# A change to a kernel

A Trainium2 kernel in Tile. Each change is traced through the code before it is run; then its result is given, and at the end why.

## The inputs

From the reference program:

~~~python
D_MODEL = 2048
BATCH = 1
SEQ = 256
DEPTH = 1
MEM_LEN = 256
RMS_EPS = 1e-6
A_HEADS = 12
A_HEAD_DIM = 128
A_WIDTH = A_HEADS * A_HEAD_DIM
MOBA_BLOCK = 256
MOBA_TOPK = 3
MOBA_Q_CHUNK = 32
REL_BUCKETS = 32
REL_MAX_DIST = 128
B_HEAD_DIM = 64
B_WIDTH = 1536
B_HEADS = B_WIDTH // B_HEAD_DIM
DECAY_LORA = max(32, int(round(1.8 * math.sqrt(D_MODEL) / 32)) * 32)
AAA_LORA = DECAY_LORA
LNX_EPS = 64e-5
C_HEADS = 4
C_HEAD_DIM = 256
C_WIDTH = C_HEADS * C_HEAD_DIM
N_BRANCHES = 3
IN_SPLITS = (3 * A_WIDTH, A_WIDTH, 3 * B_WIDTH, B_WIDTH, DECAY_LORA, AAA_LORA, C_WIDTH, C_WIDTH, N_BRANCHES * D_MODEL)
IN_WIDTH = sum(IN_SPLITS)
kernel_name = 'hybrid_moba_rwkv7_mem_block'
_first_inputs = setup_inputs
_narrow_inputs = setup_inputs
~~~

The reference program's inputs, by name, type and shape:

~~~text
x: float32 [1, 256, 2048]
mem: float32 [1, 256, 2048]
rel_bias: float32 [32, 12]
norm_g: float32 [1, 2048]
mem_norm_g: float32 [1, 2048]
w_in: float32 [1, 2048, 20672]
rw_mu_r: float32 [1, 1536]
rw_mu_k: float32 [1, 1536]
rw_mu_v: float32 [1, 1536]
rw_mu_w: float32 [1, 96]
rw_mu_a: float32 [1, 96]
rw_w0: float32 [1, 1536]
rw_w_decay2: float32 [1, 96, 1536]
rw_a0: float32 [1, 1536]
rw_w_aaa2: float32 [1, 96, 1536]
rw_k_k: float32 [1, 1536]
rw_k_a: float32 [1, 1536]
rw_r_k: float32 [1, 24, 64]
rw_lnx_w: float32 [1, 1536]
rw_lnx_b: float32 [1, 1536]
w_mem_kv: float32 [1, 2048, 2048]
w_proj_a: float32 [1, 1536, 2048]
w_proj_b: float32 [1, 1536, 2048]
w_proj_c: float32 [1, 1024, 2048]
w_out: float32 [1, 2048, 2048]
final_norm_g: float32 [2048]
~~~

## The kernel

This version passes the check below. Parts that the changes do not touch are left out, as marked.

~~~python
import math
from collections import deque
from contextlib import ExitStack
import numpy as np
import concourse.bass as bass
import concourse.tile as tile
from concourse import mybir
from concourse._compat import with_exitstack
FT = mybir.dt.float32
FR = mybir.dt.float32r
AF = mybir.ActivationFunctionType
OP = mybir.AluOpType
AX = mybir.AxisListType
T = 256
D = 2048
HA = 12
BW = 1536
NG = 6
KC = 4
CW = 256
NEG = -1.0e30
DECAY = -math.exp(-0.5)
def bucket_onehot():
    dist = 255 - np.arange(256)
    nf = np.maximum(dist, 16).astype(np.float32)
    large = 16 + (np.log(nf / np.float32(16)) / np.float32(math.log(8.0)) * np.float32(16)).astype(np.int32)
    b = np.where(dist < 16, dist, np.minimum(large, 31))
    return (np.arange(32)[:, None] == b[None, :]).astype(np.float32)
@with_exitstack
def tile_hybrid(ctx: ExitStack, tc: tile.TileContext, x, mem, rel_bias, norm_g, mem_norm_g, w_in,
# ... lines 31 to 34 left out
    const = ctx.enter_context(tc.tile_pool(name="const", bufs=1))
    big = ctx.enter_context(tc.tile_pool(name="big", bufs=1))
    wp = ctx.enter_context(tc.tile_pool(name="wp", bufs=1))
    stat = ctx.enter_context(tc.tile_pool(name="stat", bufs=2))
    psum = ctx.enter_context(tc.tile_pool(name="psum", bufs=1, space=bass.MemoryType.PSUM))
    dram = ctx.enter_context(tc.tile_pool(name="dram", bufs=1, space=bass.MemoryType.DRAM))
    ctx.enter_context(tc.manual_schedule())
    def ps_main():
        return psum.tile([128, 512], FT, name="pm", bufs=2)
    def ps_side():
        return psum.tile([128, 512], FT, name="psd", bufs=6)
    hT = big.tile([128, 16, 2, 256], FR, name="hT")
    ya = big.tile([128, 12, 256], FT, name="ya")
    yb = big.tile([128, 12, 256], FT, name="yb")
    p0 = ExitStack()
    xp = p0.enter_context(tc.tile_pool(name="xp", bufs=1))
    x_sb = xp.tile([128, 2, D], FT, name="x_sb")
    xv = x[0].rearrange("(t p) d -> p t d", p=128)
    for h in range(2):
        for t in range(2):
            cs = slice(h * D // 2, (h + 1) * D // 2)
            (nc.scalar if t else nc.sync).dma_start(x_sb[:, t, cs], xv[:, t, cs])
    ident = const.tile([128, 128], FT, name="ident")
    pool.memset(ident, 1.0)
    pool.affine_select(ident, ident, pattern=[[1, 128]], compare_op=OP.is_equal, fill=0.0,
                       base=0, channel_multiplier=-1)
    def flat(ap):
        n = 1
        for s in ap.shape:
            n *= s
        return bass.AP(tensor=ap.tensor, offset=ap.offset, ap=[[128, n // 128], [1, 128]])
    PC = {}
    def load_params(which, tag, eng):
        prow = xp.tile([128, 128], FT, name="prow" + tag)
        pool.memset(prow, 0.0)
        r0 = 0
        for nm, ap, n in which:
            if n:
                eng.dma_start(prow[r0:r0 + n, :], flat(ap))
            else:
                eng.dma_start(prow[r0:r0 + 1, 0:96], ap)
                n = 1
            PC[nm] = (tag, r0)
            r0 += n
        return prow
    par = {}
    def turn_params(prow, tag):
        p = ps_side()
        pe.transpose(p[:, 0:128], prow, ident)
        par[tag] = const.tile([128, 128], FT, name="par" + tag)
        dve.tensor_copy(par[tag], p[:, 0:128])
    def pcol(nm, i, n=128):
        tag, c = PC[nm]
        return par[tag][0:n, c + i:c + i + 1]
    prow1 = load_params((("g", norm_g, 16), ("mg", mem_norm_g, 16)), "1", nc.scalar)
    def rsqrt_a(ss, n, scale, eps, tag):
        v = stat.tile([128, n], FT, name="rs_v" + tag)
        dve.tensor_scalar(v, ss, scale, eps, op0=OP.mult, op1=OP.add)
        s = stat.tile([128, n], FT, name="rs_s" + tag)
        act.activation(s, v, AF.Sqrt)
        return v, s
    def rsqrt_b(v, s, n, tag):
        r = stat.tile([128, n], FT, name="rs_r" + tag)
        dve.reciprocal(r, s)
        dve.tensor_tensor(r, v, r, OP.mult)
        dve.tensor_tensor(s, s, r, OP.add)
        dve.tensor_scalar(s, s, 0.5, None, op0=OP.mult)
        dve.reciprocal(r, s)
        return r
    def norm_T(src, g_nm, dst, scr_pool, mid=None):
        ss = stat.tile([128, 2], FT, name="nt_ss")
        sp = stat.tile([128, 2, 2], FT, name="nt_sp")
        H = D // 2
        for h in range(2):
            for t in range(2):
                scr = scr_pool.tile([128, H], FT, name=f"nt_scr{t}")
                q = src[:, t, h * H:(h + 1) * H]
                if t:
                    dve.scalar_tensor_tensor(scr, q, 1.0, q, op0=OP.mult, op1=OP.mult, accum_out=sp[:, t, h:h + 1])
                else:
                    act.activation(scr, q, AF.Square, accum_out=sp[:, t, h:h + 1])
            if not mid:
                yield 1
        dve.tensor_reduce(ss, sp, AX.X, OP.add)
        v, s = rsqrt_a(ss, 2, 1.0 / D, 1e-6, "n")
        rstd = rsqrt_b(v, s, 2, "n")
        for h in range(2):
            cs = slice(h * H, (h + 1) * H)
            act.activation(src[:, 0, cs], src[:, 0, cs], AF.Copy, scale=rstd[:, 0:1])
            dve.tensor_scalar(src[:, 1, cs], src[:, 1, cs], rstd[:, 1:2], None, op0=OP.mult)
        if mid:
            mid()
        yield 1
        for k in range(0, 16, 4):
            ps = []
            for b in range(2):
                p = ps_side()
                pv = p.rearrange("p (a t c) -> p a t c", a=2, t=2)
                for a in range(2):
                    for t in range(2):
                        f = k + 2 * b + a
                        pe.transpose(pv[:, a, t], src[:, t, f * 128:(f + 1) * 128], ident)
                ps.append(p)
            for i in range(4):
                g = pcol(g_nm, k + i)
                q = ps[i // 2][:, (i % 2) * 256:(i % 2) * 256 + 256]
                act.activation(dst[:, k + i, 0], q, AF.Copy, scale=g)
                dve.scalar_tensor_tensor(dst[:, k + i, 1], q, g, dst[:, k + i, 0].bitcast(FT),
                                         op0=OP.mult, op1=OP.subtract)
            yield 1
    def split(dst, src):
        act.activation(dst[:, :, 0], src, AF.Copy)
        dve.tensor_tensor(dst[:, :, 1], src, dst[:, :, 0].bitcast(FT), OP.subtract)
    flags = {}
    lanes = []
    clock = [0]
    def add_lane(gen, rest=0):
        lanes.append([clock[0] + rest, gen])
    def later(rest, fn, *a):
        def g():
            fn(*a)
            yield 1
        add_lane(g(), rest)
    def step_lanes():
        clock[0] += 1
        for ln in list(lanes):
            if ln[0] > clock[0]:
                continue
            try:
                d = next(ln[1])
                ln[0] = clock[0] + (d or 1)
            except StopIteration:
                lanes.remove(ln)
    def force(*keys):
        n = 0
        while not all(k in flags for k in keys):
            step_lanes()
            n += 1
            assert n < 3000, (keys, "stuck")
        if n:
            print("forced", n, keys)
    def drain():
        n = 0
        while lanes:
            step_lanes()
            n += 1
            assert n < 3000, "stuck"
        if n:
            print("drained", n)
    def wait(*keys):
        while not all(k in flags for k in keys):
            yield 1
    class Job:
        def __init__(self, w, c0, n, kt, a, evac, mode="fm", m=128, before=None, pre=None):
            self.w, self.c0, self.n, self.kt, self.a = w, c0, n, kt, a
            self.evac, self.mode, self.m, self.before, self.pre = evac, mode, m, before, pre
    RAWA, SPA = 3, 2
    seq = []
    at = {"dma": 0, "split": 0}
    raws, wts = {}, {}
    def issue_dma():
        i = at["dma"]
        j, c = seq[i]
        r = wp.tile([128, KC, CW], FT, name="raw", bufs=RAWA)
        W = j.w.shape[-1]
        nc.sync.dma_start(r[:, :, 0:j.n], bass.AP(tensor=j.w.tensor, offset=j.w.offset + c * KC * 128 * W + j.c0,
                                                  ap=[[W, 128], [128 * W, KC], [1, j.n]]))
        raws[i] = r
        at["dma"] += 1
    def issue_split():
        i = at["split"]
        j, c = seq[i]
        w = wp.tile([128, KC, 2, CW], FR, name="wt", bufs=SPA + 1)
        r = raws.pop(i)
        act.activation(w[:, :, 0, 0:j.n], r[:, :, 0:j.n], AF.Copy)
        dve.tensor_tensor(w[:, :, 1, 0:j.n], r[:, :, 0:j.n], w[:, :, 0, 0:j.n].bitcast(FT), OP.subtract)
        wts[i] = w
        at["split"] += 1
    def prefetch(i):
        while True:
            if at["dma"] < len(seq) and at["dma"] - at["split"] < RAWA:
                issue_dma()
            elif at["split"] < min(at["dma"], i + SPA + 1):
                issue_split()
            else:
                break
    def issue_mm(i):
        j, c = seq[i]
        if c == 0:
            if j.before:
                j.before()
            j.ps = ps_main()
        if j.pre:
            j.pre(c)
        nch = j.kt // KC
        w = wts.pop(i)
        a = j.a() if callable(j.a) else j.a
        for f in range(2):
            o = j.ps[0:j.m, f * 256:(f + 1) * 256]
            for k in range(KC):
                kt = c * KC + k
                first = c == 0 and k == 0
                last = c == nch - 1 and k == KC - 1
                if j.mode == "fm":
                    wh = w[:, k, 0, f * j.m:(f + 1) * j.m]
                    wl = w[:, k, 1, f * j.m:(f + 1) * j.m]
                    ops = ((wh, a[:, kt, 0]), (wh, a[:, kt, 1]), (wl, a[:, kt, 0]))
                else:
                    ah = a[:, kt, 0, f * 128:(f + 1) * 128]
                    al = a[:, kt, 1, f * 128:(f + 1) * 128]
# ... lines 245 to 251 left out
    def two(p):
        return p.rearrange("p (a t) -> p a t", a=2)
    w_in2, wm2 = w_in[0], w_mem_kv[0]
    QA, KA, VA, ZA = 0, 1536, 3072, 4608
    RB, KB, VB, ZB = 6144, 7680, 9216, 10752
    LW, QC, ZC, GT = 12288, 12480, 13504, 14528
    E = {}
    p1 = ExitStack()
    def open_p1():
        nm = [0]
        rw = p1.enter_context(tc.tile_pool(name="rw", bufs=1))
        E["rw"] = rw
        for k, sh in (("GS", [128, 8, 4, 128]), ("XF", [128, 8, 128]), ("X64", [64, 8, 64]),
                      ("Z16", [128, 8, 32])):
            E[k] = rw.tile(sh, FT, name=k)
        pool.memset(E["GS"][64:128, :, :, 0:64], 0.0)
        for k in ("XF", "X64", "Z16"):
            pool.memset(E[k], 0.0)
        for k, n in (("lw", 97), ("la", 96)):
            E[k] = rw.tile([n, 256], FT, name=k + "_t")
    msk = const.tile([128, 2, 128], FT, name="msk")
    tri = const.tile([128, 130], FT, name="tri")
    ind = const.tile([128, 2], FT, name="ind")
    row16 = const.tile([128, 1], FT, name="row16")
    fd = dram.tile([HA, 128, 385], FT, name="fd")
    def consts_lane():
# ... lines 278 to 280 left out
        rb = xp.tile([32, HA], FT, name="rb")
        oh = xp.tile([32, 256], FT, name="oh")
# ... lines 283 to 296 left out
        fb = xp.tile([HA, 1, 385], FT, name="fb")
# ... lines 298 to 308 left out
    def shift_lerp(dst, ps, mu, done, m=128):
        rw = E["rw"]
        n = len(mu)
        raw = rw.tile([128, 2, 257], FT, name="lraw")
        pool.memset(raw[0:m, 0:n, 0:1], 0.0)
        act.activation(raw[0:m, 0:n, 1:257], ps, AF.Copy)
        d = rw.tile([128, 2, 256], FT, name="ld")
        pool.tensor_tensor(d[0:m, 0:n], raw[0:m, 0:n, 0:256], raw[0:m, 0:n, 1:257], OP.subtract)
        def fin():
            for i in range(n):
                dve.scalar_tensor_tensor(dst[i], d[0:m, i], mu[i], raw[0:m, i, 1:257], op0=OP.mult, op1=OP.add)
            done()
        later(2, fin)
    def lora_evac(ps):
        p0.close()
        open_p1()
        pool.memset(E["lw"][96:97, :], 1.0)
        def done():
            act.activation(E["lw"][0:96], E["lw"][0:96], AF.Tanh)
            flags["lora"] = True
        shift_lerp([E["lw"][0:96], E["la"]], two(ps)[0:96], [pcol("muw", 0, 96), pcol("mua", 0, 96)], done, m=96)
    St = {}
    def rkv_evac(g, nm, mu):
        def f(ps):
            if g:
                force(("rkv_free", g - 1))
            t = E["rw"].tile([128, 2, 256], FT, name=nm)
            St[nm, g] = t
            def done():
                flags[nm, g] = True
            shift_lerp([t[:, 0], t[:, 1]], two(ps), [pcol(mu, 2 * g), pcol(mu, 2 * g + 1)], done)
        return f
    def silu_evac(g, nm, free):
        def f(ps):
            if g:
                force((free, g - 1))
            z = E["rw"].tile([128, 2, 256], FT, name=nm)
            act.activation(z, two(ps), AF.Sigmoid)
            St[nm, g] = z
            def fin():
                dve.tensor_tensor(z, two(ps), z, OP.mult)
                flags[nm, g] = True
            later(1, fin)
        return f
    def keep_evac(nm, g):
        def f(ps):
            if g:
                force(("attn", g - 1))
            t = E["rw"].tile([128, 2, 256], FT, name=nm)
            act.activation(t, two(ps), AF.Copy)
            St[nm, g] = t
            flags[nm, g] = True
        return f
    def pairs_lane(g):
        rw = E["rw"]
        c0 = g * 256
        yield from wait("lora")
        if g:
            yield from wait(("decay_free", g - 1))
        wd = rw.tile([97, 256], FT, name="wd")
        wa = rw.tile([96, 256], FT, name="wa")
# ... lines 370 to 376 left out
        sg = rw.tile([128, 2, 256], FT, name="sg")
        act.activation(sg, two(p), AF.Tanh, scale=0.5)
        yield 1
        dve.tensor_scalar(sg, sg, 0.5, 0.5, op0=OP.mult, op1=OP.add)
        p = ps_side()
        av = rw.tile([128, 2, 256], FT, name="av")
        for q in range(2):
            pe.matmul(p[:, q * 256:(q + 1) * 256], wa[:, q * 128:(q + 1) * 128], E["la"], start=True, stop=True)
        for q in range(2):
            act.activation(av[:, q], p[:, q * 256:(q + 1) * 256], AF.Tanh, scale=0.5,
                           bias=pcol("a0", 2 * g + q))
        yield 1
        dve.tensor_scalar(av, av, 0.5, 0.5, op0=OP.mult, op1=OP.add)
        ep = rw.tile([128, 2, 2, 130], FT, name="ep")
        en = rw.tile([128, 2, 2, 130], FT, name="en")
# ... lines 392 to 398 left out
        yield 1
        yield from wait(("R", g), ("K", g))
        r, k = St.pop(("R", g)), St.pop(("K", g))
        kk = rw.tile([128, 2, 256], FT, name="kk")
        km = rw.tile([128, 2, 256], FT, name="km")
# ... lines 404 to 408 left out
        sq = rw.tile([128, 2, 256], FT, name="sg")
        act.activation(sq, kk, AF.Square)
        AR = rw.tile([128, 2, 2, 2, 128], FT, name="AR", bufs=2)
        tok = rw.tile([128, 2, 4, 128], FT, name="tok", bufs=2)
        nb = rw.tile([128, 2, 2, 2], FT, name="nb", bufs=2)
        bs = rw.tile([128, 2, 2, 2], FT, name="bs", bufs=2)
        esc = rw.tile([128, 2], FT, name="esc", bufs=2)
        def c2(t):
            return t.rearrange("p q (c j) -> p q c j", c=2)
# ... lines 418 to 423 left out
        if g:
            yield from wait(("gram", g - 1))
        yield 1
        Bf = rw.tile([128, 2, 2, 128], FT, name="Bf")
        Kf = rw.tile([128, 2, 2, 128], FT, name="Kf")
# ... lines 429 to 441 left out
        yield 1
        yield from wait(("V", g))
        v = St.pop(("V", g))
        for q in range(2):
# ... lines 446 to 458 left out
    def rw_lane(g, AR, Bf, Kf, tok, nb, bs, esc):
        rw, GS, XF, X64, Z16 = (E[k] for k in ("rw", "GS", "XF", "X64", "Z16"))
        if g:
            yield from wait(("state_free", g - 1))
        units = [(c * 4 + q * 2 + h, c, q, h) for c in range(2) for q in range(2) for h in range(2)]
        for u, c, q, h in units:
# ... lines 465 to 474 left out
            if h:
                yield 1
        flags["gram", g] = True
        d1 = dram.tile([4, 8, 32, 32], FT, name="d1", bufs=2)
        d2 = dram.tile([4, 8, 32, 32], FT, name="d2", bufs=2)
        for d in range(4):
            s = slice(32 * d, 32 * d + 32)
            nc.sync.dma_start(d1[d].rearrange("u s t -> s u t"), GS[s, :, 0, s])
        NB = rw.tile([32, 32, 32], FT, name="NB")
        X = rw.tile([32, 32, 32], FT, name="X")
        tmp = rw.tile([32, 2, 64], FT, name="fs_t")
# ... lines 486 to 490 left out
        def sub(t, off, *dims):
            return bass.AP(tensor=t.tensor, offset=t.offset + off, ap=[t.ap[0], [528, 2], *dims])
        for j in range(15):
            m, n = 15 - j, j + 1
            tv = tmp[:, :, 0:m * n].rearrange("p e (i c) -> p e i c", i=m)
            dve.tensor_tensor(tv, sub(NB, 32 * j + j + 1, [1, m], [0, n]), sub(X, 32 * j, [0, m], [1, n]), OP.mult)
            xs = sub(X, 32 * (j + 1), [32, m], [1, n])
            dve.tensor_tensor(xs, xs, tv, OP.add)
            if j in (4, 9):
                yield 1
        nc.sync.dma_start(d2.rearrange("d u i c -> (d u) i c"), X)
        yield 1
        XN = rw.tile([128, 8, 32], FT, name="XN")
        XT = rw.tile([128, 8, 32], FT, name="XT")
        D4 = [slice(32 * d, 32 * d + 32) for d in range(4)]
        for d in range(4):
            nc.sync.dma_start(XN[D4[d]], d2[d].rearrange("u i c -> i u c"))
# ... lines 508 to 511 left out
        for d, s in enumerate(D4):
            for u in range(8):
                pe.matmul(pv[s, u], GS[s, u, 0, s], XN[s, u, 0:16], start=True, stop=True,
                          tile_position=(32 * d, 32 * d))
        act.activation(Z16[:, :, 0:16], pv, AF.Copy, scale=row16)
        yield 1
        p = ps_side()
        pv = p[:, 0:256].rearrange("p (w u c) -> p w u c", w=2, u=8)
        for d, s in enumerate(D4):
            for u in range(8):
                pe.matmul(pv[s, 0, u], Z16[s, u], XT[s, u, 16:32], start=True, stop=True,
                          tile_position=(32 * d, 32 * d))
                pe.matmul(pv[s, 1, u], XT[s, u], Z16[s, u, 0:16], start=True, stop=True,
                          tile_position=(32 * d, 32 * d))
        dve.tensor_tensor(XT[:, :, 16:32], XT[:, :, 16:32], pv[:, 0], OP.add)
        dve.tensor_tensor(XN[:, :, 0:16], XN[:, :, 0:16], pv[:, 1], OP.add)
        yield 1
# ... lines 529 to 532 left out
        Z = rw.tile([128, 8, 32], FT, name="Z")
# ... lines 534 to 554 left out
        Z2 = rw.tile([128, 8, 64], FT, name="Z2")
# ... lines 556 to 567 left out
        Y = rw.tile([128, 8, 64], FT, name="Y")
        S = rw.tile([128, 2, 64], FT, name="S")
        hv = [(q, h) for q in range(2) for h in range(2)]
        def by_h(t):
            return t.rearrange("p (q h) v -> p h q v", h=2)
        for c in range(2):
            W = rw.tile([128, 2, 4, 64], FT, name="W")
# ... lines 575 to 599 left out
            for h in range(2):
                p = ps_side()
                pv = p[:, 0:128].rearrange("p (q v) -> p q v", q=2)
                rows = slice(64 * h, 64 * h + 64)
                for q in range(2):
                    i = q * 2 + h
# ... lines 606 to 609 left out
                    pe.matmul(pv[:, q], GS[:, u, 1], W[:, 1, i], start=False, stop=True)
                act.activation(by_h(Y[:, c * 4:c * 4 + 4])[:, h], pv, AF.Copy)
            yield 1
        flags["state_free", g] = True
        lnw = rw.tile([128, 2, 256], FT, name="lnw")
        for i, ap in enumerate((lnx_w, lnx_b)):
            pool.dma_start(lnw[:, i], bass.AP(tensor=ap.tensor, offset=ap.offset + g * 256, ap=[[0, 128], [1, 256]]))
        mean = rw.tile([128, 8], FT, name="gn_m")
        dve.tensor_reduce(mean, Y, AX.X, OP.add)
        dve.tensor_scalar(mean, mean, 1.0 / 64, None, op0=OP.mult)
        def b64(t):
            return t.rearrange("p (u o) -> p u o", o=1).to_broadcast([128, 8, 64])
        dve.tensor_tensor(Y, Y, b64(mean), OP.subtract)
        yield 1
        Yq = rw.tile([128, 8, 64], FT, name="Yq")
        act.activation(Yq, Y, AF.Square)
        yield 1
        var = rw.tile([128, 8], FT, name="gn_v")
        dve.tensor_reduce(var, Yq, AX.X, OP.add)
        sv, ssq = rsqrt_a(var, 8, 1.0 / 64, 64e-5, "g")
        yield 1
        rstd = rsqrt_b(sv, ssq, 8, "g")
        dve.tensor_tensor(Y, Y, b64(rstd), OP.mult)
        Yc = Y.rearrange("p (c x) v -> p c (x v)", c=2)
        for i, op in ((0, OP.mult), (1, OP.add)):
            pool.tensor_tensor(Yc, Yc, lnw[:, i:i + 1].to_broadcast([128, 2, 256]), op)
        for q in range(2):
            for c in range(2):
                dve.tensor_tensor(
                    Yq[:, c * 4 + 2 * q:c * 4 + 2 * q + 2], tok[:, q, c].rearrange("p (h v) -> p h v", h=2),
                    bs[:, q, c].rearrange("p (h o) -> p h o", o=1).to_broadcast([128, 2, 64]), OP.mult)
        yield 2
        dve.tensor_tensor(Y, Y, Yq, OP.add)
        flags["pair_free", g] = True
        yield 1
        yield from wait(("zsb", g))
        p = ps_side()
        pv = p.rearrange("p (q c t) -> p q c t", q=2, c=2)
# ... lines 648 to 650 left out
        dve.tensor_tensor(yb[:, 2 * g:2 * g + 2], two(p), St.pop(("zsb", g)), OP.mult)
        flags["rw", g] = True
        yield 1
    def attn_a(g):
        rw = E["rw"]
        bias = rw.tile([128, 2, 256], FT, name="bias")
        pool.dma_start(bias, bass.AP(tensor=fd.tensor, offset=fd.offset + 2 * g * 128 * 385 + 127,
                                     ap=[[384, 128], [128 * 385, 2], [1, 256]]))
        yield from wait(("qa", g), ("ka", g))
        q, k = St[("qa", g)], St[("ka", g)]
        p1_, p0_ = ps_side(), ps_side()
# ... lines 662 to 665 left out
        s = rw.tile([128, 2, 384], FT, name="as")
# ... lines 667 to 669 left out
        mx = rw.tile([128, 2, 2], FT, name="amx", bufs=2)
        sm = rw.tile([128, 2, 2], FT, name="asm", bufs=2)
# ... lines 672 to 675 left out
        for h in range(2):
            for i, sl in parts:
                act.activation(s[:, h, sl], s[:, h, sl], AF.Exp, bias=mx[:, i, h:h + 1], accum_out=sm[:, i, h:h + 1])
        yield 1
        dve.reciprocal(sm, sm)
        for h in range(2):
            for i, sl in parts:
                dve.tensor_scalar(s[:, h, sl], s[:, h, sl], sm[:, i, h:h + 1], None, op0=OP.mult)
        yield 1
        pT = rw.tile([128, 2, 384], FT, name="pT")
        for h in range(2):
            p = ps_side()
            for i, o in ((0, 256), (1, 0), (2, 128)):
                pe.transpose(p[:, i * 128:i * 128 + 128], s[:, h, o:o + 128], ident)
            act.activation(pT[:, h], p[:, 0:384], AF.Copy)
        yield 1
        yield from wait(("va", g), ("zsa", g))
        v = St[("va", g)]
        p = ps_side()
        for h in range(2):
            pe.matmul(p[:, h * 256:h * 256 + 256], v[:, 0, h * 128:h * 128 + 128], pT[:, h, 0:256],
                      start=True, stop=False, skip_group_check=True)
            pe.matmul(p[:, h * 256 + 128:h * 256 + 256], v[:, 1, h * 128:h * 128 + 128], pT[:, h, 256:384],
                      start=False, stop=True, skip_group_check=True)
        dve.tensor_tensor(ya[:, 2 * g:2 * g + 2], two(p), St[("zsa", g)], OP.mult)
        flags["attn", g] = True
        yield 1
    norm = norm_T(x_sb, "g", hT, xp, mid=lambda: (turn_params(prow1, "1"), prefetch(0)))
    def lora_pre(c):
        if c == 0:
            next(norm)
            add_lane(consts_lane())
        next(norm)
    jobs = [Job(w_in2, LW, 192, 16, hT, lora_evac, m=96, pre=lora_pre)]
    RJ, AJ = [], []
    for g in range(NG):
        c = g * 256
        RJ += [Job(w_in2, RB + c, 256, 16, hT, rkv_evac(g, "R", "mur"), before=(lambda g=g: add_lane(pairs_lane(g)))),
               Job(w_in2, KB + c, 256, 16, hT, rkv_evac(g, "K", "muk")),
               Job(w_in2, VB + c, 256, 16, hT, rkv_evac(g, "V", "muv")),
               Job(w_in2, ZB + c, 256, 16, hT, silu_evac(g, "zsb", "rw"))]
        AJ += [Job(w_in2, QA + c, 256, 16, hT, keep_evac("qa", g)),
               Job(w_in2, KA + c, 256, 16, hT, keep_evac("ka", g), before=(lambda g=g: add_lane(attn_a(g)))),
               Job(w_in2, ZA + c, 256, 16, hT, silu_evac(g, "zsa", "attn")),
               Job(w_in2, VA + c, 256, 16, hT, keep_evac("va", g), mode="tm")]
    for g in range(NG):
        r, a = RJ[4 * g:4 * g + 4], AJ[3 * g:3 * g + 3]
        jobs += [r[0], r[1], r[2], a[0], a[1], r[3], a[2]]
    jobs += AJ[3 * NG:]
    p2 = ExitStack()
    def open_p2():
        drain()
        p1.close()
        late = ctx.enter_context(tc.tile_pool(name="late", bufs=1))
        E["ycs"] = late.tile([128, 8, 2, 256], FR, name="ycs")
        cw = p2.enter_context(tc.tile_pool(name="cw", bufs=1))
        E["cw"] = cw
        E["mT"] = cw.tile([128, 16, 2, 256], FR, name="mT")
        for k in ("qc", "zc", "kmm"):
            E[k] = cw.tile([128, 8, 256], FT, name=k)
        E["vmm"] = cw.tile([128, 2, 1024], FT, name="vmm")
        m_sb = cw.tile([128, 2, D], FT, name="m_sb")
        nc.sync.dma_start(m_sb, mem[0].rearrange("(t p) d -> p t d", p=128))
        def mem_lane():
            yield 3
            yield from norm_T(m_sb, "mg", E["mT"], cw)
            flags["mT"] = True
        add_lane(mem_lane())
    def c_evac(k, i):
        def f(ps):
            act.activation(E[k][:, 2 * i:2 * i + 2], two(ps), AF.Copy)
            flags[k, i] = True
        return f
    def zc_evac(i):
        def f(ps):
            z = E["zc"][:, 2 * i:2 * i + 2]
            act.activation(z, two(ps), AF.Sigmoid)
            def fin():
                dve.tensor_tensor(z, two(ps), z, OP.mult)
                flags["zc", i] = True
            later(1, fin)
        return f
    def vm_evac(i):
        def f(ps):
            act.activation(E["vmm"][:, :, i * 256:i * 256 + 256], two(ps), AF.Copy)
            flags["vm", i] = True
        return f
    def attn_c(h):
        cw = E["cw"]
        qc, kmm, vmm, zc = (E[k] for k in ("qc", "kmm", "vmm", "zc"))
        yield from wait(("qc", h), ("kmm", h))
        p = ps_side()
        pv = p.rearrange("p (t m) -> p t m", t=2)
        for t in range(2):
            for d in range(2):
                pe.matmul(pv[:, t], qc[:, 2 * h + d, t * 128:t * 128 + 128], kmm[:, 2 * h + d], start=(d == 0),
                          stop=(d == 1))
        mx = cw.tile([128, 4], FT, name="cmx", bufs=2)
        s = cw.tile([128, 2, 256], FT, name="cs")
        dve.tensor_reduce(mx[:, 0:2], pv, AX.X, OP.max)
        dve.tensor_scalar(mx[:, 0:2], mx[:, 0:2], -1.0 / 16, None, op0=OP.mult)
        yield 1
        for t in range(2):
            act.activation(s[:, t], pv[:, t], AF.Exp, bias=mx[:, t:t + 1], scale=1.0 / 16,
                           accum_out=mx[:, 2 + t:3 + t])
        yield 1
        dve.reciprocal(mx[:, 2:4], mx[:, 2:4])
        for t in range(2):
            dve.tensor_scalar(s[:, t], s[:, t], mx[:, 2 + t:3 + t], None, op0=OP.mult)
        yield 1
        p = ps_side()
        pv = p.rearrange("p (k t q) -> p k t q", k=2, t=2)
        for k in range(2):
            for t in range(2):
                pe.transpose(pv[:, k, t], s[:, t, k * 128:k * 128 + 128], ident)
        pT = cw.tile([128, 2, 256], FT, name="cpT")
        act.activation(pT, two(p), AF.Copy)
        yield 1
        yield from wait(("vm", h))
        p = ps_side()
        pv = p.rearrange("p (d q) -> p d q", d=2)
        for d in range(2):
            for k in range(2):
                pe.matmul(pv[:, d], vmm[:, k, h * 256 + d * 128:h * 256 + d * 128 + 128], pT[:, k],
                          start=(k == 0), stop=(k == 1))
        yt = cw.tile([128, 2, 256], FT, name="yt")
        act.activation(yt, pv, AF.Copy)
        yield from wait(("zc", h))
        yield 1
        dve.tensor_tensor(yt, yt, zc[:, 2 * h:2 * h + 2], OP.mult)
        yield 1
        split(E["ycs"][:, 2 * h:2 * h + 2], yt)
        yield 1
    def attn_c_all():
        for h in range(4):
            yield from attn_c(h)
    jobs += [Job(w_in2, QC + 256 * i, 256, 16, hT, c_evac("qc", i), before=(open_p2 if i == 0 else None)) for i in range(4)]
    jobs += [Job(wm2, 256 * i, 256, 16, lambda: E["mT"], c_evac("kmm", i),
                 before=((lambda: (force("mT"), add_lane(attn_c_all()))) if i == 0 else None)) for i in range(4)]
    jobs += [Job(wm2, 1024 + 256 * i, 256, 16, lambda: E["mT"], vm_evac(i), mode="tm") for i in range(4)]
    jobs += [Job(w_in2, ZC + 256 * i, 256, 16, hT, zc_evac(i)) for i in range(4)]
    s3 = ExitStack()
    def open_p3():
        drain()
        p2.close()
        late2 = ctx.enter_context(tc.tile_pool(name="late2", bufs=1))
        E["mg"] = late2.tile([128, 16, 2, 256], FR, name="mg")
        p3 = s3.enter_context(tc.tile_pool(name="p3", bufs=1))
        E["p3"] = p3
        for nm, n in (("a", 12), ("b", 12)):
            E["y" + nm + "s"] = p3.tile([128, n, 2, 256], FR, name="y" + nm + "s")
        def split_lane():
            for nm, y in (("a", ya), ("b", yb)):
                for i in range(0, 12, 2):
                    split(E["y" + nm + "s"][:, i:i + 2], y[:, i:i + 2])
                    yield 1
                flags["y" + nm + "s"] = True
        add_lane(split_lane())
    gates = {}
    def gate_evac(nm):
        def f(ps):
            t = E["p3"].tile([128, 2, 256], FT, name="gt" + nm)
            act.activation(t, two(ps), AF.Sigmoid)
            gates[nm] = t
        return f
    def proj_evac(nm, c):
        def f(ps):
            g = gates[nm]
            dve.tensor_tensor(g, two(ps), g, OP.mult)
            if nm == "b":
                pool.tensor_tensor(g, g, gates["a"], OP.add)
            if nm == "c":
                dve.tensor_tensor(g, g, gates["b"], OP.add)
                split(E["mg"][:, 2 * c:2 * c + 2], g)
        return f
    wps = {"a": (w_proj_a[0], 12), "b": (w_proj_b[0], 12), "c": (w_proj_c[0], 8)}
    for c in range(8):
        for i, nm in enumerate("abc"):
            jobs.append(Job(w_in2, GT + i * D + c * 256, 256, 16, hT, gate_evac(nm),
                            before=(open_p3 if c == 0 and i == 0 else None)))
        for nm in "abc":
            w, kt = wps[nm]
            jobs.append(Job(w, c * 256, 256, kt, lambda nm=nm: E["y" + nm + "s"], proj_evac(nm, c),
                            before=((lambda nm=nm: force("y" + nm + "s")) if c == 0 and nm != "c" else None)))
    def open_p4():
        s3.close()
        p4 = ctx.enter_context(tc.tile_pool(name="p4", bufs=1))
        E["p4"] = p4
        E["xo"] = p4.tile([128, 2, D], FT, name="xo")
        E["xg"] = p4.tile([128, 2, D], FT, name="xg")
        E["sso"] = p4.tile([128, 2, 8], FT, name="sso")
        E["gfin"] = p4.tile([128, 1, D], FT, name="gfin")
        nc.sync.dma_start(E["xo"], xv)
        nc.scalar.dma_start(E["gfin"], bass.AP(tensor=final_norm_g.tensor, offset=final_norm_g.offset,
                                               ap=[[0, 128], [1, D]]))
    def out_evac(c):
        def f(ps):
            cs = slice(c * 256, c * 256 + 256)
            xo = E["xo"]
            dve.tensor_tensor(xo[:, :, cs], two(ps), xo[:, :, cs], OP.add)
            s = E["p4"].tile([128, 2, 256], FT, name="osq", bufs=2)
            for t in range(2):
                act.activation(s[:, t], xo[:, t, cs], AF.Square, accum_out=E["sso"][:, t, c:c + 1])
            (dve if c == 7 else pool).tensor_tensor(E["xg"][:, :, cs], xo[:, :, cs],
                                                    E["gfin"][:, :, cs].to_broadcast([128, 2, 256]), OP.mult)
        return f
    wo = w_out[0]
    jobs += [Job(wo, c * 256, 256, 16, lambda: E["mg"], out_evac(c), mode="tm", before=(open_p4 if c == 0 else None))
             for c in range(8)]
    for j in jobs:
        for c in range(j.kt // KC):
            seq.append((j, c))
    for _ in range(RAWA):
        issue_dma()
    for i in range(len(seq)):
        if i:
            prefetch(i)
        issue_mm(i)
        step_lanes()
    ss = stat.tile([128, 2], FT, name="o_ss")
    dve.tensor_reduce(ss, E["sso"], AX.X, OP.add)
    v, s = rsqrt_a(ss, 2, 1.0 / D, 1e-6, "n")
    rstd = rsqrt_b(v, s, 2, "n")
    ov = out[0].rearrange("(t p) d -> p t d", p=128)
    xo, xg = E["xo"], E["xg"]
    for q in range(2):
        cs = slice(q * 1024, q * 1024 + 1024)
        act.activation(xo[:, 0, cs], xg[:, 0, cs], AF.Copy, scale=rstd[:, 0:1])
        dve.tensor_scalar(xo[:, 1, cs], xg[:, 1, cs], rstd[:, 1:2], None, op0=OP.mult)
        nc.scalar.dma_start(ov[:, 0, cs], xo[:, 0, cs])
        nc.sync.dma_start(ov[:, 1, cs], xo[:, 1, cs])
_INS = ['x', 'mem', 'rel_bias', 'norm_g', 'mem_norm_g', 'w_in', 'rw_mu_r', 'rw_mu_k', 'rw_mu_v', 'rw_mu_w',
        'rw_mu_a', 'rw_w0', 'rw_w_decay2', 'rw_a0', 'rw_w_aaa2', 'rw_k_k', 'rw_k_a', 'rw_r_k', 'rw_lnx_w',
        'rw_lnx_b', 'w_mem_kv', 'w_proj_a', 'w_proj_b', 'w_proj_c', 'w_out', 'final_norm_g']
_OUTS = [((1, 256, 2048), 'float32')]
def kernel(**inputs):
    import numpy as _np
    import concourse.bacc as _bacc
    import concourse.tile as _tile
    from concourse import mybir as _mybir
    from concourse.bass_utils import run_bass_kernel_spmd as _run
    nc = _bacc.Bacc("TRN2", target_bir_lowering=False, num_devices=1)
    arrays, args = {}, []
    for name in _INS + ['onehot']:
        a = bucket_onehot() if name == 'onehot' else _np.ascontiguousarray(inputs[name])
        arrays[f"in_{name}_dram"] = a
        args.append(nc.dram_tensor(f"in_{name}_dram", a.shape, _mybir.dt.from_np(a.dtype), kind="ExternalInput").ap())
    for i, (shape, dtype) in enumerate(_OUTS):
        dt = _mybir.dt.from_np(_np.dtype(dtype))
        args.append(nc.dram_tensor(f"out_{i}_dram", shape, dt, kind="ExternalOutput").ap())
# ... lines 926 to 931 left out
~~~

## The check

Each version is built for the chip and then run in the instruction-level simulator with its race detector on. The run must end, and the outputs must be finite and agree with the reference within bounds. A version can fail by a data race, a semaphore race, a deadlock, NaN or inf, wrong values, a read of memory that it has not written, or a refusal by the build. The simulator fills memory that was never written with NaN and refuses most reads of bytes that still belong to an earlier tile. Tile gives a tile its slot at its first write; tiles of one tag take their slots in the order in which the code first writes them, while other ready work may be reordered; a deadlock over slots is found when the kernel is built.

## Change 1, to the kernel above

~~~diff
--- before.py
+++ after.py
@@ -58,6 +58,13 @@
     pool.memset(ident, 1.0)
     pool.affine_select(ident, ident, pattern=[[1, 128]], compare_op=OP.is_equal, fill=0.0,
                        base=0, channel_multiplier=-1)
+    epsc = const.tile([128, 2], FT, name="epsc")
+    pool.memset(epsc[:, 0:1], 1e-6)
+    pool.memset(epsc[:, 1:2], 64e-5)
+    warm = const.tile([128, 1], FT, name="warm")
+    def load_sqrt():
+        act.activation(warm, epsc[:, 0:1], AF.Sqrt)
+    load_sqrt()
     def flat(ap):
         n = 1
         for s in ap.shape:
@@ -88,35 +95,33 @@
         return par[tag][0:n, c + i:c + i + 1]
     prow1 = load_params((("g", norm_g, 16), ("mg", mem_norm_g, 16)), "1", nc.scalar)
     def rsqrt_a(ss, n, scale, eps, tag):
+        s = stat.tile([128, n], FT, name="rs_s" + tag)
+        act.activation(s, ss, AF.Sqrt, scale=scale, bias=epsc[:, eps:eps + 1])
         v = stat.tile([128, n], FT, name="rs_v" + tag)
-        dve.tensor_scalar(v, ss, scale, eps, op0=OP.mult, op1=OP.add)
-        s = stat.tile([128, n], FT, name="rs_s" + tag)
-        act.activation(s, v, AF.Sqrt)
+        dve.tensor_scalar(v, ss, scale, (1e-6, 64e-5)[eps], op0=OP.mult, op1=OP.add)
         return v, s
     def rsqrt_b(v, s, n, tag):
         r = stat.tile([128, n], FT, name="rs_r" + tag)
         dve.reciprocal(r, s)
-        dve.tensor_tensor(r, v, r, OP.mult)
-        dve.tensor_tensor(s, s, r, OP.add)
-        dve.tensor_scalar(s, s, 0.5, None, op0=OP.mult)
-        dve.reciprocal(r, s)
+        dve.tensor_tensor(s, r, r, OP.mult)
+        dve.scalar_tensor_tensor(s, s, -0.5, v, op0=OP.mult, op1=OP.mult)
+        dve.scalar_tensor_tensor(r, s, 1.5, r, op0=OP.add, op1=OP.mult)
         return r
-    def norm_T(src, g_nm, dst, scr_pool, mid=None):
+    def norm_T(src, g_nm, dst, scr, mid=None):
         ss = stat.tile([128, 2], FT, name="nt_ss")
         sp = stat.tile([128, 2, 2], FT, name="nt_sp")
         H = D // 2
         for h in range(2):
             for t in range(2):
-                scr = scr_pool.tile([128, H], FT, name=f"nt_scr{t}")
                 q = src[:, t, h * H:(h + 1) * H]
                 if t:
-                    dve.scalar_tensor_tensor(scr, q, 1.0, q, op0=OP.mult, op1=OP.mult, accum_out=sp[:, t, h:h + 1])
+                    dve.scalar_tensor_tensor(scr[:, t], q, 1.0, q, op0=OP.mult, op1=OP.mult, accum_out=sp[:, t, h:h + 1])
                 else:
-                    act.activation(scr, q, AF.Square, accum_out=sp[:, t, h:h + 1])
+                    act.activation(scr[:, t], q, AF.Square, accum_out=sp[:, t, h:h + 1])
             if not mid:
                 yield 1
         dve.tensor_reduce(ss, sp, AX.X, OP.add)
-        v, s = rsqrt_a(ss, 2, 1.0 / D, 1e-6, "n")
+        v, s = rsqrt_a(ss, 2, 1.0 / D, 0, "n")
         rstd = rsqrt_b(v, s, 2, "n")
         for h in range(2):
             cs = slice(h * H, (h + 1) * H)
@@ -214,7 +219,7 @@
         while True:
             if at["dma"] < len(seq) and at["dma"] - at["split"] < RAWA:
                 issue_dma()
-            elif at["split"] < min(at["dma"], i + SPA + 1):
+            elif at["split"] < min(at["dma"], i + SPA + 1, 2 * i + 1):
                 issue_split()
             else:
                 break
@@ -357,7 +362,7 @@
             t = E["rw"].tile([128, 2, 256], FT, name=nm)
             act.activation(t, two(ps), AF.Copy)
             St[nm, g] = t
-            flags[nm, g] = True
+            later(1, lambda: flags.update({(nm, g): True}))
         return f
     def pairs_lane(g):
         rw = E["rw"]
@@ -496,7 +501,7 @@
             dve.tensor_tensor(tv, sub(NB, 32 * j + j + 1, [1, m], [0, n]), sub(X, 32 * j, [0, m], [1, n]), OP.mult)
             xs = sub(X, 32 * (j + 1), [32, m], [1, n])
             dve.tensor_tensor(xs, xs, tv, OP.add)
-            if j in (4, 9):
+            if j % 3 == 2:
                 yield 1
         nc.sync.dma_start(d2.rearrange("d u i c -> (d u) i c"), X)
         yield 1
@@ -626,7 +631,7 @@
         yield 1
         var = rw.tile([128, 8], FT, name="gn_v")
         dve.tensor_reduce(var, Yq, AX.X, OP.add)
-        sv, ssq = rsqrt_a(var, 8, 1.0 / 64, 64e-5, "g")
+        sv, ssq = rsqrt_a(var, 8, 1.0 / 64, 1, "g")
         yield 1
         rstd = rsqrt_b(sv, ssq, 8, "g")
         dve.tensor_tensor(Y, Y, b64(rstd), OP.mult)
@@ -700,7 +705,7 @@
         dve.tensor_tensor(ya[:, 2 * g:2 * g + 2], two(p), St[("zsa", g)], OP.mult)
         flags["attn", g] = True
         yield 1
-    norm = norm_T(x_sb, "g", hT, xp, mid=lambda: (turn_params(prow1, "1"), prefetch(0)))
+    norm = norm_T(x_sb, "g", hT, xp.tile([128, 2, D // 2], FT, name="nt_scr"), mid=lambda: (turn_params(prow1, "1"), issue_split()))
     def lora_pre(c):
         if c == 0:
             next(norm)
@@ -720,7 +725,7 @@
                Job(w_in2, VA + c, 256, 16, hT, keep_evac("va", g), mode="tm")]
     for g in range(NG):
         r, a = RJ[4 * g:4 * g + 4], AJ[3 * g:3 * g + 3]
-        jobs += [r[0], r[1], r[2], a[0], a[1], r[3], a[2]]
+        jobs += [r[0], r[1], r[2], a[0], a[1], a[2], r[3]]
     jobs += AJ[3 * NG:]
     p2 = ExitStack()
     def open_p2():
@@ -738,13 +743,13 @@
         nc.sync.dma_start(m_sb, mem[0].rearrange("(t p) d -> p t d", p=128))
         def mem_lane():
             yield 3
-            yield from norm_T(m_sb, "mg", E["mT"], cw)
+            yield from norm_T(m_sb, "mg", E["mT"], E["vmm"])
             flags["mT"] = True
         add_lane(mem_lane())
     def c_evac(k, i):
         def f(ps):
             act.activation(E[k][:, 2 * i:2 * i + 2], two(ps), AF.Copy)
-            flags[k, i] = True
+            later(1, lambda: flags.update({(k, i): True}))
         return f
     def zc_evac(i):
         def f(ps):
@@ -758,7 +763,7 @@
     def vm_evac(i):
         def f(ps):
             act.activation(E["vmm"][:, :, i * 256:i * 256 + 256], two(ps), AF.Copy)
-            flags["vm", i] = True
+            later(1, lambda: flags.update({("vm", i): True}))
         return f
     def attn_c(h):
         cw = E["cw"]
@@ -771,7 +776,7 @@
                 pe.matmul(pv[:, t], qc[:, 2 * h + d, t * 128:t * 128 + 128], kmm[:, 2 * h + d], start=(d == 0),
                           stop=(d == 1))
         mx = cw.tile([128, 4], FT, name="cmx", bufs=2)
-        s = cw.tile([128, 2, 256], FT, name="cs")
+        s = cw.tile([128, 2, 256], FT, name="cs", bufs=2)
         dve.tensor_reduce(mx[:, 0:2], pv, AX.X, OP.max)
         dve.tensor_scalar(mx[:, 0:2], mx[:, 0:2], -1.0 / 16, None, op0=OP.mult)
         yield 1
@@ -788,7 +793,7 @@
         for k in range(2):
             for t in range(2):
                 pe.transpose(pv[:, k, t], s[:, t, k * 128:k * 128 + 128], ident)
-        pT = cw.tile([128, 2, 256], FT, name="cpT")
+        pT = cw.tile([128, 2, 256], FT, name="cpT", bufs=4)
         act.activation(pT, two(p), AF.Copy)
         yield 1
         yield from wait(("vm", h))
@@ -798,7 +803,7 @@
             for k in range(2):
                 pe.matmul(pv[:, d], vmm[:, k, h * 256 + d * 128:h * 256 + d * 128 + 128], pT[:, k],
                           start=(k == 0), stop=(k == 1))
-        yt = cw.tile([128, 2, 256], FT, name="yt")
+        yt = cw.tile([128, 2, 256], FT, name="yt", bufs=2)
         act.activation(yt, pv, AF.Copy)
         yield from wait(("zc", h))
         yield 1
@@ -806,22 +811,20 @@
         yield 1
         split(E["ycs"][:, 2 * h:2 * h + 2], yt)
         yield 1
-    def attn_c_all():
-        for h in range(4):
-            yield from attn_c(h)
     jobs += [Job(w_in2, QC + 256 * i, 256, 16, hT, c_evac("qc", i), before=(open_p2 if i == 0 else None)) for i in range(4)]
     jobs += [Job(wm2, 256 * i, 256, 16, lambda: E["mT"], c_evac("kmm", i),
-                 before=((lambda: (force("mT"), add_lane(attn_c_all()))) if i == 0 else None)) for i in range(4)]
-    jobs += [Job(wm2, 1024 + 256 * i, 256, 16, lambda: E["mT"], vm_evac(i), mode="tm") for i in range(4)]
-    jobs += [Job(w_in2, ZC + 256 * i, 256, 16, hT, zc_evac(i)) for i in range(4)]
+                 before=((lambda: (force("mT"), [add_lane(attn_c(h)) for h in range(4)])) if i == 0 else None)) for i in range(4)]
+    vj = [Job(wm2, 1024 + 256 * i, 256, 16, lambda: E["mT"], vm_evac(i), mode="tm") for i in range(4)]
+    zj = [Job(w_in2, ZC + 256 * i, 256, 16, hT, zc_evac(i)) for i in range(4)]
+    jobs += [vj[0], vj[1], zj[0], vj[2], zj[1], vj[3], zj[2], zj[3]]
     s3 = ExitStack()
     def open_p3():
         drain()
         p2.close()
         late2 = ctx.enter_context(tc.tile_pool(name="late2", bufs=1))
+        E["late2"] = late2
         E["mg"] = late2.tile([128, 16, 2, 256], FR, name="mg")
         p3 = s3.enter_context(tc.tile_pool(name="p3", bufs=1))
-        E["p3"] = p3
         for nm, n in (("a", 12), ("b", 12)):
             E["y" + nm + "s"] = p3.tile([128, n, 2, 256], FR, name="y" + nm + "s")
         def split_lane():
@@ -834,7 +837,7 @@
     gates = {}
     def gate_evac(nm):
         def f(ps):
-            t = E["p3"].tile([128, 2, 256], FT, name="gt" + nm)
+            t = E["late2"].tile([128, 2, 256], FT, name="gt" + nm)
             act.activation(t, two(ps), AF.Sigmoid)
             gates[nm] = t
         return f
@@ -845,8 +848,11 @@
             if nm == "b":
                 pool.tensor_tensor(g, g, gates["a"], OP.add)
             if nm == "c":
-                dve.tensor_tensor(g, g, gates["b"], OP.add)
-                split(E["mg"][:, 2 * c:2 * c + 2], g)
+                m = E["mg"][:, 2 * c:2 * c + 2]
+                gb = gates["b"]
+                later(1, lambda: dve.tensor_tensor(g, g, gb, OP.add))
+                later(2, lambda: act.activation(m[:, :, 0], g, AF.Copy))
+                later(3, lambda: dve.tensor_tensor(m[:, :, 1], g, m[:, :, 0].bitcast(FT), OP.subtract))
         return f
     wps = {"a": (w_proj_a[0], 12), "b": (w_proj_b[0], 12), "c": (w_proj_c[0], 8)}
     for c in range(8):
@@ -861,6 +867,7 @@
         s3.close()
         p4 = ctx.enter_context(tc.tile_pool(name="p4", bufs=1))
         E["p4"] = p4
+        load_sqrt()
         E["xo"] = p4.tile([128, 2, D], FT, name="xo")
         E["xg"] = p4.tile([128, 2, D], FT, name="xg")
         E["sso"] = p4.tile([128, 2, 8], FT, name="sso")
@@ -868,6 +875,10 @@
         nc.sync.dma_start(E["xo"], xv)
         nc.scalar.dma_start(E["gfin"], bass.AP(tensor=final_norm_g.tensor, offset=final_norm_g.offset,
                                                ap=[[0, 128], [1, D]]))
+    def by_g(c):
+        cs = slice(c * 256, c * 256 + 256)
+        pool.tensor_tensor(E["xg"][:, :, cs], E["xo"][:, :, cs],
+                           E["gfin"][:, :, cs].to_broadcast([128, 2, 256]), OP.mult)
     def out_evac(c):
         def f(ps):
             cs = slice(c * 256, c * 256 + 256)
@@ -875,9 +886,13 @@
             dve.tensor_tensor(xo[:, :, cs], two(ps), xo[:, :, cs], OP.add)
             s = E["p4"].tile([128, 2, 256], FT, name="osq", bufs=2)
             for t in range(2):
-                act.activation(s[:, t], xo[:, t, cs], AF.Square, accum_out=E["sso"][:, t, c:c + 1])
-            (dve if c == 7 else pool).tensor_tensor(E["xg"][:, :, cs], xo[:, :, cs],
-                                                    E["gfin"][:, :, cs].to_broadcast([128, 2, 256]), OP.mult)
+                if c == 7 and t:
+                    dve.scalar_tensor_tensor(s[:, t], xo[:, t, cs], 1.0, xo[:, t, cs], op0=OP.mult, op1=OP.mult,
+                                             accum_out=E["sso"][:, t, c:c + 1])
+                else:
+                    act.activation(s[:, t], xo[:, t, cs], AF.Square, accum_out=E["sso"][:, t, c:c + 1])
+            if c < 7:
+                by_g(c)
         return f
     wo = w_out[0]
     jobs += [Job(wo, c * 256, 256, 16, lambda: E["mg"], out_evac(c), mode="tm", before=(open_p4 if c == 0 else None))
@@ -894,10 +909,11 @@
         step_lanes()
     ss = stat.tile([128, 2], FT, name="o_ss")
     dve.tensor_reduce(ss, E["sso"], AX.X, OP.add)
-    v, s = rsqrt_a(ss, 2, 1.0 / D, 1e-6, "n")
+    v, s = rsqrt_a(ss, 2, 1.0 / D, 0, "n")
     rstd = rsqrt_b(v, s, 2, "n")
     ov = out[0].rearrange("(t p) d -> p t d", p=128)
     xo, xg = E["xo"], E["xg"]
+    by_g(7)
     for q in range(2):
         cs = slice(q * 1024, q * 1024 + 1024)
         act.activation(xo[:, 0, cs], xg[:, 0, cs], AF.Copy, scale=rstd[:, 0:1])
~~~

### Trace

1. Diff, hunk by hunk.
 - `epsc` [128,2] and `warm` [128,1] in const; two pool memsets; `load_sqrt()` on ACT.
 - `rsqrt_a`: ACT computes the Sqrt of `scale*ss + epsc`; DVE builds `v`. `rsqrt_b`: new formula.
 - `norm_T`: takes a scratch tile instead of a pool.
 - `prefetch`: extra bound `2 * i + 1`; `mid` calls `issue_split()`.
 - `keep_evac`, `c_evac`, `vm_evac`: flags set through `later(1, ...)`.
 - `rw_lane`: yields at j = 2, 5, 8, 11, 14. Job order: a[2] before r[3].
 - Mem norm: scratch is `E["vmm"]`.
 - `attn_c`: `cs` bufs 2, `cpT` bufs 4, `yt` bufs 2; four lanes instead of one; V and ZC jobs interleaved.
 - Gate tiles move from p3 to late2; the "c" merge is deferred over three steps.
 - `load_sqrt()` in `open_p4`; `by_g` split out; c == 7, t == 1 squares on DVE; `by_g(7)` in the tail.

2. `epsc` and `warm`. Both columns are written by `pool.memset` before `load_sqrt()` reads column 0. The bias is a [128,1] pointer operand, which the Trainium skill (ScalarE) allows beside an immediate scale. `warm` is written twice by ACT and never read. Column 1 is read only for `eps` = 1, after its memset.

3. Is the arithmetic still the reciprocal root? With r = 1/s: `s = r*r`, then `s = (s * -0.5) * v`, then `r = (s + 1.5) * r`, which is r(1.5 − 0.5·v·r²). That is a Newton step for v^(-1/2), with v computed from the same ss, scale and eps on DVE. Call sites pass index 0 (1e-6) or 1 (64e-5), matching the old constants. Values hold.

4. Weight stream at the start. Three raws are issued before the loop. `issue_mm(0)` calls `lora_pre(0)`; its first `next(norm)` runs to `mid`, which splits chunk 0, so `wts.pop(0)` finds its key. `mid` is truthy, so the yield in the squares loop is skipped; the yields are 1 + 4, and `lora_pre` makes 2 + 1 + 1 + 1 = 5 calls.
 At i = 1: dma 3, split 1, so raw 3 goes out; split bound min(4,4,3) = 3 and splits 1 and 2 follow, with more raws between. Before `issue_mm(1)`, wt 1 and 2 are live.
 At i = 2 the bound is min(dma,5,5); wt 2, 3, 4 are live in three slots, 0 and 1 consumed. From there the old bound governs. A raw is issued only while dma − split < 3, so three raw slots suffice.

5. Scratch. `xp.tile([128, 2, D // 2])` is created while xp is open and equals the two former 4 KiB tiles. For mem, `E["vmm"]` is [128,2,1024], so `scr[:, t]` is [128,1024], the shape of `q`. `force("mT")` completes the norm before the first kmm job, and `vm_evac` overwrites vmm only after that. No live data is lost.

6. Delayed flags. `later(1, f)` made in an evac runs in the `step_lanes` of the same trip; a waiting lane earlier in the list sees it one step later. The lambdas close over the arguments of `keep_evac`, `c_evac`, `vm_evac`, so no loop variable is shared. `force` and `drain` step lanes, so they deliver the flags too.

7. Could swapping r[3] and a[2] leave a force unsatisfiable? The order within AJ is unchanged, so ("attn", g−1) still depends on earlier AJ jobs only. The evac of a[2] forces attn only, never zsb. zsb g still precedes R(g+1), so `rw_lane(g+1)`, which the printed flags tie to the pairs of g+1, cannot reach its own `Y` while lane g is still waiting for zsb g. `lraw`/`ld` finish two steps after R, K or V, and those jobs are four trips apart. Left-out parts of pairs_lane and attn_a are not relied on. The extra yields in the j loop keep program order; NB, X and tmp belong to one lane until `state_free`.

8. Four `attn_c` lanes: can a slot be demanded before its owner's last use? Count trips from kmm3's last chunk = 0. kmm jobs are 4 trips apart. A lane writes `cs` and `cmx` one step after its flag and makes its last `cs` read three steps later, so two slots suffice. `cpT` has a slot per lane. For `yt`: v0 ends at 4, v1 at 8, z0 at 12, v2 at 16, z1 at 20, v3 at 24, z2 at 28, z3 at 32.
 yt0 is written at 5; zc0's fin runs in step 12; lane 0 sees it at 13, multiplies at 14, splits at 15. yt2 takes that slot at 17. yt1 is written at 9, split at 23; yt3 comes at 25. Every old use is emitted before the new first write. PSUM side tiles span at most one yield per lane, within six.

9. SBUF in the p2 phase is tight, so in bytes per partition. big: 32768 + 12288 + 12288 = 57344. wp: 3·4096 + 3·8192 = 36864. late: 16384. cw: mT 32768, qc/zc/kmm 24576, vmm 8192, m_sb 16384, cs 4096, cpT 8192, yt 4096, cmx 64 = 98368. Sum 208960.
 const: ident 512, two parameter tables 1024 (par1 is printed; the remaining parameters number under 128 rows by their widths), msk 1024, tri 544 padded, and ind, row16, epsc, warm at 32 each = 128; 3232. stat: nine tags × 32 × 2 = 576. Total 212768.
 The Trainium skill (SBUF) gives about 208 KiB usable, 212992. It fits, with less than 224 bytes left. The growth is 10240 − 8192 = 2048 in cw plus 64 in const. consts_lane is partly left out, so a further const tile there would change this; none is printed.

10. Other phases. p3: 57344 + 36864 + 16384 + mg 32768 + gates 6144 + two split tiles 49152 = 198656 plus const and stat, unchanged by moving the gates. p4 is smaller.

11. Deferred merge. Let the last proj-c chunk be trip n. The add is emitted in step n, the ACT copy in step n+1, the subtract in step n+2. With c = 7 these overlap w_out: chunks 0, 1, 2 at trips n+1 to n+3 read kt 0..11, and chunk 3 at n+4 reads kt 12..15, where mg[14:16] sits. Both writes precede it. This takes the evac to be called in its own last trip (issue_mm is partly left out); a trip of slack remains.
 `s3.close()` at n+1 frees p3, while the pending lambdas touch `g` and `m`, both in late2. `gb` and `g` are captured; the next gate a evac is four trips on, and gate b and c later still, so one slot each suffices.

12. Tail. `sso[:, 1, 7:8]` comes from DVE, `sso[:, 0, 7:8]` from ACT; the reduce follows both. `by_g(7)` reads xo and gfin on GpSimd, all in SBUF, and fills xg columns 1792:2048 before the final scaling reads them; the scaling's overwrite of xo comes after, ordered by Tile's tracking. The two SBUF inputs of each new DVE instruction start at partition 0.

13. Weighing. No fault was followed to a failure. The closest places are the p2 space total, less than 224 bytes under the limit with some const lines unseen, and the `yt` slots, closed by yt0's split at 15 before yt2's write at 17. The riskiest new access is the deferred write of mg[14:16], closed by w_out reading kt 12..15 only in its fourth chunk. The forecast is a pass, with a build refusal for space as the main alternative.

Verdict before the run: it passes the check (chance of passing: 77 in 100).

### Result

The version passed the check.

## Why change 1 passed

A near version deadlocked:

~~~text
DeadlockException: Deadlock detected!
Tile cpT_10509 (needed by I-10510, InstActivation from kernel.py::797) is waiting for a slot of tag 'cpT' (without tag= or offset=, a tile's tag is its name) of pool 'cw' (bufs=2); all of that tag's slots are held by cpT_10231, cpT_10370.
Tile raw_10514 (needed by I-10515, InstDMACopy from kernel.py::205) is waiting for a slot of tag 'raw' (without tag= or offset=, a tile's tag is its name) of pool 'wp' (bufs=3); all of that tag's slots are held by raw_10414, raw_10445, raw_10477.
If the tiles on a line above must be live at the same time, raise bufs= for their tag or give some of them another tag.
[cut]
~~~

From that version to this one:

~~~diff
--- before.py
+++ after.py
@@ -794,5 +794,5 @@
             for t in range(2):
                 pe.transpose(pv[:, k, t], s[:, t, k * 128:k * 128 + 128], ident)
-        pT = cw.tile([128, 2, 256], FT, name="cpT", bufs=2)
+        pT = cw.tile([128, 2, 256], FT, name="cpT", bufs=4)
         act.activation(pT, two(p), AF.Copy)
         yield 1
@@ -815,6 +815,7 @@
     jobs += [Job(wm2, 256 * i, 256, 16, lambda: E["mT"], c_evac("kmm", i),
                  before=((lambda: (force("mT"), [add_lane(attn_c(h)) for h in range(4)])) if i == 0 else None)) for i in range(4)]
-    jobs += [Job(wm2, 1024 + 256 * i, 256, 16, lambda: E["mT"], vm_evac(i), mode="tm") for i in range(4)]
-    jobs += [Job(w_in2, ZC + 256 * i, 256, 16, hT, zc_evac(i)) for i in range(4)]
+    vj = [Job(wm2, 1024 + 256 * i, 256, 16, lambda: E["mT"], vm_evac(i), mode="tm") for i in range(4)]
+    zj = [Job(w_in2, ZC + 256 * i, 256, 16, hT, zc_evac(i)) for i in range(4)]
+    jobs += [vj[0], vj[1], zj[0], vj[2], zj[1], vj[3], zj[2], zj[3]]
     s3 = ExitStack()
     def open_p3():
@@ -822,7 +823,7 @@
         p2.close()
         late2 = ctx.enter_context(tc.tile_pool(name="late2", bufs=1))
+        E["late2"] = late2
         E["mg"] = late2.tile([128, 16, 2, 256], FR, name="mg")
         p3 = s3.enter_context(tc.tile_pool(name="p3", bufs=1))
-        E["p3"] = p3
         for nm, n in (("a", 12), ("b", 12)):
             E["y" + nm + "s"] = p3.tile([128, n, 2, 256], FR, name="y" + nm + "s")
@@ -837,5 +838,5 @@
     def gate_evac(nm):
         def f(ps):
-            t = E["p3"].tile([128, 2, 256], FT, name="gt" + nm)
+            t = E["late2"].tile([128, 2, 256], FT, name="gt" + nm)
             act.activation(t, two(ps), AF.Sigmoid)
             gates[nm] = t
~~~

The tightest place is `attn_c`, where four lanes overlap. Count trips from kmm3's last chunk as 0. A lane writes `cpT` four steps after its kmm flag: at -8, -4, 0 and 4. It reads `cpT` only after `yield from wait(("vm", h))`; v0 ends at 4, so lane 0 reads at 5. With `bufs=2`, the third write, at 0, needs a slot whose reader is issued at 5.

The near version's message names this wait: the `InstActivation` for `cpT` waits while two `cpT` tiles hold all the slots. It does not name the closing edge. Likely that write stalls ACT, the splits queued behind it cannot free `raw`, and the v0 product that lane 0 needs never runs; the `raw` line fits. `bufs=4` gives every lane its own slot.

`yt` keeps two slots, and the order `vj[0], vj[1], zj[0], vj[2], ...` protects it: yt0 is split at 15, yt2 is written at 17. With all V jobs before ZC, yt2 would be written at 13 and yt0 split at 23, so raising `cpT` alone would likely deadlock on `yt` (not run).

The rule, where `tc.manual_schedule()` fixes each engine's order as in this kernel: a slot's old tile must finish its reads without needing anything queued behind the new tile's first write.

On a chip. No chip run of this version is shown, and a pass in the simulator leaves that open.

The trace in hindsight. The forecast was right. Step 8 decided it: "`cpT` has a slot per lane" and yt0's split at 15 before yt2's write at 17 both recount correctly.

One detail in step 8 is false: "A lane writes `cs` and `cmx` one step after its flag". Only `cmx` is written then; `cs` is first written by the Exp, two steps after. Its last read, at four steps, stands, so the closure holds.

Step 9's sum recounts to 212768, but its two parameter tables and its const list rest on left-out lines; the successful build settles that it fits. Step 11 assumed the evac's place in left-out `issue_mm`, and step 7 left lines of pairs_lane and attn_a unseen; the pass settles both for the check.

To carry over. When one sequential lane becomes several concurrent lanes, list for each tag the trip of every first write and of the old tile's last read, including reads held back by a flag from a later job; putting each last read before the write that reuses its slot, by `bufs`, the job order or a wait on a flag, is the safe way.
